# A change to a kernel

A Trainium2 kernel in Tile. Each change is traced through the code before it is run; then its result is given, and at the end why.

## The inputs

From the reference program:

~~~python
D_MODEL = 1024
BATCH = 1
SEQ = 256
DEPTH = 2
EPS = 1e-6
POOL_WINDOWS = (2, 4, 8, 16)
N_POOL_GROUPS = len(POOL_WINDOWS)
POOL_GROUP_DIM = D_MODEL // N_POOL_GROUPS
HEAD_DIM = 64
HEADS_PER_GROUP = D_MODEL // HEAD_DIM
DILATED_PATTERNS = ((128, 1), (512, 4), (2048, 16))
N_ATT_GROUPS = len(DILATED_PATTERNS)
N_HEADS_TOTAL = N_ATT_GROUPS * HEADS_PER_GROUP
Q_WIDTH = N_HEADS_TOTAL * HEAD_DIM
KV_WIDTH = 2 * Q_WIDTH
MERGED_WIDTH = HEADS_PER_GROUP * HEAD_DIM
QBLK = 128
NEG_INF = -1e30
N_BUCKETS = 32
MAX_EXACT = N_BUCKETS // 2
MAX_DISTANCE = 2048
D_FF_DENSE = ((8 * D_MODEL // 3 + 255) // 256) * 256
N_EXPERTS = 8
TOP_K = 2
D_FF_EXPERT = 7 * D_MODEL // 2
MOE_BLOCK = 256
N_A_LAYERS = DEPTH // 2
N_B_LAYERS = DEPTH - N_A_LAYERS
N_DENSE = (DEPTH + 1) // 2
N_MOE = DEPTH // 2
kernel_name = "yoco_pool_dilated_moe_hybrid"
_drawn_inputs = setup_inputs
def setup_inputs(seed: int = 0) -> dict:
    key = jax.random.key(seed)
    ks = jax.random.split(key, 20)
    def nrm(k, shape, fan_in):
        return jax.random.normal(k, shape, jnp.float32) * (fan_in ** -0.5)
    def gain(k, shape):
        return 1.0 + 0.05 * jax.random.normal(k, shape, jnp.float32)
    return {
        "x": jax.random.normal(ks[0], (BATCH, SEQ, D_MODEL), jnp.float32),
        "a_norm": gain(ks[1], (N_A_LAYERS, D_MODEL)),
        "a_proj": nrm(ks[2], (N_A_LAYERS, N_POOL_GROUPS, POOL_GROUP_DIM, POOL_GROUP_DIM), POOL_GROUP_DIM),
        "a_scale": gain(ks[3], (N_A_LAYERS, D_MODEL)),
        "kv_norm": gain(ks[4], (D_MODEL,)),
        "w_kv": nrm(ks[5], (D_MODEL, KV_WIDTH), D_MODEL),
        "b_norm": gain(ks[6], (N_B_LAYERS, D_MODEL)),
        "w_q": nrm(ks[7], (N_B_LAYERS, D_MODEL, Q_WIDTH), D_MODEL),
        "w_o": nrm(ks[8], (N_B_LAYERS, MERGED_WIDTH, D_MODEL), MERGED_WIDTH),
        "rel_bias": 0.5 * jax.random.normal(ks[9], (N_BUCKETS, N_HEADS_TOTAL), jnp.float32),
        "ffn_norm": gain(ks[10], (DEPTH, D_MODEL)),
        "dense_w_gate": nrm(ks[11], (N_DENSE, D_MODEL, D_FF_DENSE), D_MODEL),
        "dense_w_up": nrm(ks[12], (N_DENSE, D_MODEL, D_FF_DENSE), D_MODEL),
        "dense_w_down": nrm(ks[13], (N_DENSE, D_FF_DENSE, D_MODEL), D_FF_DENSE),
        "moe_router": nrm(ks[14], (N_MOE, D_MODEL, N_EXPERTS), D_MODEL),
        "moe_w_gate": nrm(ks[15], (N_MOE, N_EXPERTS, D_MODEL, D_FF_EXPERT), D_MODEL),
        "moe_w_up": nrm(ks[16], (N_MOE, N_EXPERTS, D_MODEL, D_FF_EXPERT), D_MODEL),
        "moe_w_down": nrm(ks[17], (N_MOE, N_EXPERTS, D_FF_EXPERT, D_MODEL), D_FF_EXPERT),
        "final_norm": gain(ks[18], (D_MODEL,)),
    }
def setup_inputs(seed=0):
    import zlib
    import numpy as np
    out = dict(_drawn_inputs(seed))
    spreads = {}
    factors = {'b_norm': 3.869}
    for name, (base, spread) in spreads.items():
        noise = np.random.default_rng([zlib.crc32(name.encode()), seed]).standard_normal(out[name].shape)
        drawn = base * np.exp(spread * noise) if base else spread * noise
        out[name] = __import__('jax').numpy.asarray(drawn.astype(out[name].dtype))
    for name, factor in factors.items():
        out[name] = (out[name] * factor).astype(out[name].dtype)
    return out
~~~

## The kernel

This version passes the check below. Parts that the changes do not touch are left out, as marked.

~~~python
import math
from contextlib import ExitStack
import numpy as np
import concourse.bacc as _bacc
import concourse.bass as bass
import concourse.tile as tile
from concourse import mybir
from concourse._compat import with_exitstack
from concourse.bass_utils import run_bass_kernel_spmd
F32 = mybir.dt.float32
F32R = mybir.dt.float32r
I32 = mybir.dt.int32
U32 = mybir.dt.uint32
AF = mybir.ActivationFunctionType
ALU = mybir.AluOpType
AX = mybir.AxisListType
# ... lines 17 to 22 stand in the diff
T = 256
D = 1024
NK = D // P
FF = 2816
NE = 8
FE = 3584
EPS = 1e-6
# ... lines 30 to 32 left out
NBUCKETS = 32
MAX_EXACT = 16
MAX_DISTANCE = 2048
A_NORM, A_SCALE, KV_NORM, B_NORM, FFN0, FFN1 = 0, 8, 16, 24, 32, 40
SEGS = 5
PHASES = 7
def shape_constants():
# ... lines 40 to 46 stand in the diff
        inside = (t[:, None] <= t[None, :]) & (t[:, None] > t[None, :] - w)
        cnt = np.minimum(t + 1, w).astype(np.float32)
        band[g] = inside.astype(np.float32) / cnt[None, :] - np.eye(T, dtype=np.float32)
    bands = np.concatenate([band[:, :P, :], band[:, P:, P:]], axis=2)
    bands = np.ascontiguousarray(bands.transpose(1, 0, 2))
    delta = (4 * (np.arange(P)[None, :] - 63) + np.arange(PHASES)[:, None] - 3).reshape(-1)
    n = np.maximum(delta, 0)
    nf = np.maximum(n, 1).astype(np.float32)
    large = MAX_EXACT + (np.log(nf / np.float32(MAX_EXACT)) / np.float32(math.log(MAX_DISTANCE / MAX_EXACT))
                         * np.float32(NBUCKETS - MAX_EXACT)).astype(np.int32)
    bucket = np.where(n < MAX_EXACT, n, np.minimum(large, NBUCKETS - 1))
    onehot = (np.arange(NBUCKETS)[:, None] == bucket[None, :]).astype(np.float32)
    mask = np.zeros((48, PHASES * P), np.float32)
    for g, (w, d) in enumerate(PATTERNS):
        ok = (delta >= 0) & (delta % d == 0) & (n // d <= w // d)
        mask[16 * g:16 * g + 16] = np.where(ok, 0.0, NEG)[None, :]
    return misc, bands, onehot, mask
@with_exitstack
def trunk(ctx, tc, x, a_norm, a_proj, a_scale, kv_norm, w_kv, b_norm, w_q, w_o, rel_bias,
          ffn_norm, w_gate, w_up, w_down, moe_router, moe_gate, moe_up, moe_down, final_norm,
# ... lines 67 to 71 left out
    moe_router, moe_gate, moe_up, moe_down = moe_router[0], moe_gate[0], moe_up[0], moe_down[0]
    cst = ctx.enter_context(tc.tile_pool(name="cst", bufs=1))
    small = ctx.enter_context(tc.tile_pool(name="small", bufs=2))
    rawp = ctx.enter_context(tc.tile_pool(name="rawp", bufs=RING))
    whp = ctx.enter_context(tc.tile_pool(name="whp", bufs=4))
    wlp = ctx.enter_context(tc.tile_pool(name="wlp", bufs=4))
    resid = ctx.enter_context(tc.tile_pool(name="resid", bufs=1))
    psA = ctx.enter_context(tc.tile_pool(name="psA", bufs=4, space=PSUM))
    psB = ctx.enter_context(tc.tile_pool(name="psB", bufs=4, space=PSUM))
    dpool = ctx.enter_context(tc.tile_pool(name="dpool", bufs=1, space=DRAM))
    def phase(name, bufs=1, side=None):
        c = ExitStack()
        return c, c.enter_context(tc.tile_pool(name=name, bufs=bufs, side=side, reuse_waits="tile"))
    def bankA(name):
        return psA.tile([P, 512], F32, tag="a", name=name)
    def bankB(name):
        return psB.tile([P, 512], F32, tag="b", name=name)
# ... lines 89 to 91 left out
    def later(n, fn, rank=1):
        serial[0] += 1
        pending.append((clock[0] + n, rank, serial[0], fn))
    def tick():
        clock[0] += 1
        while True:
            due = [p for p in pending if p[0] <= clock[0]]
            if not due:
                break
            due.sort(key=lambda p: p[:3])
            pending.remove(due[0])
            due[0][3]()
# ... lines 104 to 111 stand in the diff
    part_pools = [(whp, wlp)]
    turn = [0]
    def split(raw, name):
        rows, cols = raw.shape[1], raw.shape[2]
        hp_, lp_ = part_pools[turn[0] % len(part_pools)]
        turn[0] += 1
        h = hp_.tile([P, 1024], F32R, tag="wh", name=f"wh_{name}")[:, :rows * cols]
        l = lp_.tile([P, 1024], F32R, tag="wl", name=f"wl_{name}")[:, :rows * cols]
        hv = h.rearrange("p (k n) -> p k n", k=rows)
        lv = l.rearrange("p (k n) -> p k n", k=rows)
        nc.scalar.activation(hv, raw, AF.Copy)
        nc.vector.tensor_sub(lv, raw, hv.bitcast(F32))
        return hv, lv
    def mm3(o, terms, start, stop, weights_first):
        n = len(terms)
        for k, (wh, wl, xh, xl) in enumerate(terms):
            for m, xx in enumerate((xh, xl)):
                a, b = (wh, xx) if weights_first else (xx, wh)
                nc.tensor.matmul(o, a, b, start=start and k == 0 and m == 0, stop=False)
        for k, (wh, wl, xh, xl) in enumerate(terms):
            a, b = (wl, xh) if weights_first else (xh, wl)
# ... lines 133 to 174 stand in the diff
            def mm(wh, wl, j=j):
                mm3(outs(j), [(wh[:, k, :], wl[:, k, :], xh()[:, k, :], xl()[:, k, :]) for k in range(rows)],
                    start, stop, True)
            step(u, lambda raw, j=j: raw[:, :, j * P:(j + 1) * P], f"{name}_{j}", mm, post if j == 1 else None)
    misc = cst.tile([P, 3 * P], F32, name="misc")
    ident = misc[:, 0:P]
    tri = misc[:, P:2 * P]
    iota = misc[:, 2 * P:3 * P]
    vt = cst.tile([P, 48], F32, name="vt")
    ones = cst.tile([P, P], F32, name="ones")
    nc.vector.memset(ones, 1.0)
    mhalf = cst.tile([P, 2], F32, name="mhalf")
    nc.vector.memset(mhalf, -0.5)
    def rstd_of(ss, name):
        v = small.tile([P, 2], F32, tag="rv", name=f"rv_{name}")
        nc.vector.tensor_scalar(v, ss, 1.0 / D, EPS, op0=ALU.mult, op1=ALU.add)
        r = cst.tile([P, 2], F32, name=f"rstd_{name}")
        nc.gpsimd.tensor_tensor(r, v, mhalf, op=ALU.pow)
        return r
    def sum_squares(sq, name):
        sqs = small.tile([P, T], F32, tag="dg", name=f"sqs_{name}", bufs=1)
        nc.vector.tensor_reduce(sqs, sq.rearrange("p k t -> p t k"), axis=AX.X, op=ALU.add)
        return sqs
    def token_rstd(sqs, name):
        ps = bankB(f"ps_st_{name}")
        for i in range(2):
            nc.tensor.matmul(ps[:, i:i + 1], sqs[:, i * P:(i + 1) * P], ones[:, 0:1], start=True, stop=True)
        r = rstd_of(ps[:, 0:2], name)
        dg = small.tile([P, 2, P], F32, tag="dg", name=f"dg_{name}", bufs=1)
# ... lines 204 to 221 left out
    h2 = resid.tile([P, 2, D], F32, name="h2")
    sq = h2.rearrange("p i (k t) -> p (i k) t", t=T)
    hT_ctx, hp = phase("hp", side="right")
    hT = hp.tile([P, NK, T], F32, name="hT")
    px_ctx, xp = phase("xp")
# ... lines 227 to 233 left out
    for off, src in ((A_NORM, a_norm), (A_SCALE, a_scale), (KV_NORM, kv_norm), (B_NORM, b_norm)):
# ... lines 235 to 241 left out
    ss = small.tile([P, 2], F32, tag="ss", name="ss_x")
# ... lines 243 to 246 left out
    for k in range(NK):
        if k % 2 == 0:
            pt = bankB(f"ps_xT{k}")
# ... lines 250 to 299 left out
    def after_first():
# ... lines 301 to 303 left out
        fp = ff["ctx"].enter_context(tc.tile_pool(name="fp", bufs=1, reuse_waits="tile"))
        ff["t"] = ff["ctx"].enter_context(tc.tile_pool(name="ft", bufs=2, reuse_waits="tile"))
        ff["H"] = fp.tile([P, FF // P, T], F32R, name="hH")
        ff["L"] = fp.tile([P, FF // P, T], F32R, name="hL")
    def ffn_block(b):
        c0 = b * 256
        ps = {}
# ... lines 311 to 330 left out
            nc.vector.tensor_sub(ff["L"][:, 2 * b:2 * b + 2, :], u, hh.bitcast(F32))
# ... lines 332 to 339 left out
    def down_block(b):
        pd = {}
        def out(j):
            if j not in pd:
                pd[j] = bankA(f"ps_d{b}_{j}")
            return pd[j][:, :T]
        def done():
            for j in range(2):
                k = 2 * b + j
                nc.vector.tensor_add(hT[:, k, :], pd[j][:, :T], hT[:, k, :])
                gained_pair(ff["akH"], ff["akL"], hT[:, k, :], k, KV_NORM)
            for k in (2 * b, 2 * b + 1):
                nc.scalar.activation(sq[:, k, :], hT[:, k, :], AF.Square)
            if b == D // 256 - 1:
                st["sq"] = sum_squares(sq, "a")
                later(2, lambda: st.__setitem__("pair", token_rstd(st["sq"], "a")))
                later(3, lambda: st.__setitem__("rb", spread_rstd(st["pair"][1], "a")))
                later(6, residual_tokens)
        r0 = 0
        for rows in (8, 8, 6):
            project(w_down[r0 * P:(r0 + rows) * P, b * 256:(b + 1) * 256], rows,
                    lambda r0=r0, rows=rows: ff["H"][:, r0:r0 + rows, :],
                    lambda r0=r0, rows=rows: ff["L"][:, r0:r0 + rows, :],
                    out, r0 == 0, r0 + rows == FF // P, f"d{b}_{r0}", done if r0 + rows == FF // P else None)
            r0 += rows
    for b in range(D // 256):
        down_block(b)
    at_ctx = ExitStack()
# ... lines 368 to 380 stand in the diff
    def residual_tokens():
        for i in range(2):
            for q in range(2):
                pt = bankB(f"ps_h1{i}_{q}")
# ... lines 385 to 390 stand in the diff
        tb = av["ap"].tile([P, 4, SEGS, P], F32, tag="tb", name=f"tb{b}")
        tv = tb.rearrange("p h s c -> p (h s) c")
        for r in range(2):
            for rk in range(2):
                src = bass.AP(tensor=fd.tensor, offset=fd.offset + (4 * b * SEGS * 3 + r + rk) * P,
                              ap=[[1, 64], [3 * P, 4 * SEGS], [1, 64]])
                nc.scalar.dma_start(tv[r * 64:(r + 1) * 64, :, rk * 64:(rk + 1) * 64], src)
        return tb
    SEG_KEYS = (((0, 1), (0, 0), (1, 0), (2, 0)), ((0, 0), (2, 1), (1, 1), (0, 1)))
    def scores(b, h, i, tb, sm):
        nm = f"{b}_{h}_{i}"
        j, q0 = h // 2, 64 * (h % 2)
        pl = bankB(f"ps_l{nm}")
        for s, (g, kt) in enumerate(SEG_KEYS[i]):
            nc.tensor.matmul(pl[:, s * P:(s + 1) * P], kvT["q", g][q0:q0 + 64, j, i * P:(i + 1) * P],
                             kvT["k", g][q0:q0 + 64, j, kt * P:(kt + 1) * P], start=True, stop=True)
        lg = av["at"].tile([P, 512], F32, tag="lg", name=f"lg{nm}", bufs=4)
        mx = av["at"].tile([P, 2], F32, tag="mx", name=f"mx{nm}", bufs=4)
        sl = slice(0, 4) if i == 0 else slice(4, 0, -1)
        nc.vector.tensor_tensor_reduce(out=lg.rearrange("p (s c) -> p s c", s=4),
                                       in0=pl.rearrange("p (s c) -> p s c", s=4), in1=tb[:, h, sl, ::-1],
                                       op0=ALU.add, op1=ALU.max, scale=1.0, scalar=-3e38, accum_out=mx[:, 0:1])
        nc.vector.tensor_scalar(mx[:, 1:2], mx[:, 0:1], -1.0, None, op0=ALU.mult)
        nc.scalar.activation(lg, lg, AF.Exp, bias=mx[:, 1:2], accum_out=sm[:, i, h:h + 1])
        return lg
    def transpose_probs(b, h, i, lg):
        nm = f"{b}_{h}_{i}"
        pt = bankB(f"ps_pT{nm}")
        for c in range(4):
            nc.tensor.transpose(pt[:, c * P:(c + 1) * P], lg[:, c * P:(c + 1) * P], ident)
        prT = st["late"].tile([P, 512], F32, tag="prT", name=f"prT{nm}")
        nc.scalar.activation(prT, pt, AF.Copy)
        return prT
    def attend(b, h, i, prT, pU):
        o = pU[:, i * T + h * 64:i * T + (h + 1) * 64]
# ... lines 426 to 450 stand in the diff
                oh, ol = o["o"]
                for i in range(2):
                    pw = bankA(f"ps_o{b}_{n}_{i}")
                    mm3(pw, [(wh[:, k, :], wl[:, k, :], oh[:, k, i * P:(i + 1) * P], ol[:, k, i * P:(i + 1) * P])
# ... lines 455 to 460 stand in the diff
        c0 = b * 256
        cur = {"b": b, "probs": {}}
        def begin():
            cur["tb"] = bias_tile(b)
            cur["sm"] = av["at"].tile([P, 2, 4], F32, tag="sm", name=f"sm{b}")
            if prev is not None:
                def bank():
                    prev["U"] = bankB(f"ps_U{prev['b']}")
                later(1, bank)
                for n, (h, i) in enumerate(ITEMS):
                    later(1 + n * 3 // 4, lambda h=h, i=i: attend(prev["b"], h, i, prev["probs"][h, i], prev["U"]))
                later(8, lambda: prev.__setitem__("on", merged(prev["b"], prev["U"], prev["sm"])))
                later(10, lambda: prev.__setitem__("o", turn_merged(prev["b"], prev["on"])))
        then(begin)
        def key_query(g, nm, src, xs_):
            box = {}
            def out(j):
                if not box:
                    box["p"] = bankA(f"ps_{nm}{b}_{g}")
                return box["p"][:, j * T:(j + 1) * T]
            def done():
                if "rb" not in st:
                    later(2, done)
                    return
                rb2 = st["rb"].unsqueeze(1).to_broadcast([P, 2, T])
                dst = av["ap"].tile([P, 2, T], F32, tag=f"{nm}T{g}", name=f"{nm}T{b}_{g}")
                pkv = box["p"].rearrange("p (j t) -> p j t", j=2)
                if nm == "k":
                    nc.vector.tensor_mul(dst, pkv, rb2)
                else:
                    nc.vector.scalar_tensor_tensor(dst, pkv, 0.125, rb2, op0=ALU.mult, op1=ALU.mult)
                kvT[nm, g] = dst
# ... lines 493 to 499 left out
        def start_scores():
            def do_scores(h, i):
                lg = scores(b, h, i, cur["tb"], cur["sm"])
                later(1, lambda: cur["probs"].__setitem__((h, i), transpose_probs(b, h, i, lg)), 0)
            for n, (h, i) in enumerate(ITEMS):
                later(n // 2, lambda h=h, i=i: do_scores(h, i))
        then(start_scores)
        def values(g):
            v0 = 3 * D + g * D + c0
            u = unit(w_kv[:, v0:v0 + 256], NK, 256, f"v{b}_{g}")
            pv = {}
            def done():
                vv = av["ap"].tile([P, 2, T], F32, tag=f"v{g}", name=f"vv{b}_{g}")
                for i in range(2):
                    nc.scalar.activation(vv[:, i, :], pv[i][:, :T], AF.Copy, scale=st["pair"][0][:, i:i + 1])
                kvT["v", g] = vv
            for kh in range(2):
                def mm(wh, wl, kh=kh):
                    for i in range(2):
                        if kh == 0:
                            pv[i] = bankA(f"ps_v{b}_{g}_{i}")
                        ts = slice(i * P, (i + 1) * P)
                        mm3(pv[i][:, :T], [(wh[:, k, :], wl[:, k, :], ff["akH"][:, 4 * kh + k, ts],
                                            ff["akL"][:, 4 * kh + k, ts]) for k in range(4)],
                            kh == 0, kh == 1, False)
                step(u, lambda raw, kh=kh: raw[:, 4 * kh:4 * kh + 4, :], f"v{b}_{g}_{kh}", mm,
                     done if kh == 1 else None)
        for g in range(NG):
            values(g)
        return cur
# ... lines 530 to 633 stand in the diff
            for i in range(2):
                nc.tensor.matmul(px[:, c * P:(c + 1) * P], xm[:, i, k * P:(k + 1) * P], oh[:, i, :],
                                 start=(i == 0), stop=(i == 1))
        pxv = px.rearrange("p (c s) -> p c s", c=4)
# ... lines 638 to 644 stand in the diff
        nc.scalar.activation(ohT.rearrange("p i t -> p (i t)"), po[:, :T], AF.Copy)
    def moe_unit(src, acc, xs_, k0, start, stop, name, post=None):
        u = unit(src, 4, 512, name)
        for kk in range(2):
            def mm(wh, wl, kk=kk):
                xh, xl = xs_()
                c = k0 + 2 * kk
                mm3(acc(), [(wh[:, k, :], wl[:, k, :], xh[:, c + k, :], xl[:, c + k, :]) for k in range(2)],
                    start and kk == 0, stop and kk == 1, False)
            step(u, lambda raw, kk=kk: raw[:, 2 * kk:2 * kk + 2, :], f"{name}_{kk}", mm, post if kk == 1 else None)
# ... lines 655 to 662 stand in the diff
            pt = bankB(f"ps_hT{sfx}{e}_{b}")
            for c in range(4):
                nc.tensor.transpose(pt[:, c * P:(c + 1) * P], hs[:, c * P:(c + 1) * P], ident)
            ptv = pt.rearrange("p (c s) -> p c s", c=4)
            hh = hid["H"][:, 4 * b:4 * b + 4, :]
            nc.scalar.activation(hh, ptv, AF.Copy)
            nc.vector.tensor_sub(hid["L"][:, 4 * b:4 * b + 4, :], ptv, hh.bitcast(F32))
        def scatter(yH, yL, n, i):
            ohT = got()[3]
            pz = bankB(f"ps_z{sfx}{e}_{n}_{i}")
# ... lines 673 to 679 stand in the diff
            def acc(w):
                def f():
                    if w not in ps:
                        ps[w] = bankA(f"ps_m{w}{nm}")
# ... lines 684 to 690 stand in the diff
                later(TURN, lambda: turn_hidden(ps["h"], b))
            for w, src, fn in (("g", moe_gate, gate_done), ("u", moe_up, up_done)):
                for kh in range(2):
                    moe_unit(src[e, kh * 512:(kh + 1) * 512, b * 512:(b + 1) * 512], acc(w),
# ... lines 695 to 700 stand in the diff
        def down_half(n):
            box = {}
            def acc():
                if not box:
                    box["p"] = bankA(f"ps_y{sfx}{e}_{n}")
# ... lines 706 to 713 stand in the diff
                    later(2 + i, lambda i=i: scatter(yH, yL, n, i))
            for q in range(FE // 512):
                moe_unit(moe_down[e, q * 512:(q + 1) * 512, n * 512:(n + 1) * 512], acc,
                         lambda: (hid["H"], hid["L"]), 4 * q, q == 0, q == FE // 512 - 1,
# ... lines 718 to 739 stand in the diff
                g = onehots(e, late, "o")
                for q in range(2):
# ... lines 742 to 757 stand in the diff
        "final_norm"]
_CONSTS = ("misc", "band", "onehot", "mask")
def kernel(**inputs):
    arrays = {f"in_{n}_dram": np.ascontiguousarray(inputs[n]) for n in _INS}
    for n, c in zip(_CONSTS, shape_constants()):
        arrays[f"const_{n}_dram"] = c
# ... lines 764 to 766 left out
    out = nc.dram_tensor("out_0_dram", (1, T, D), F32, kind="ExternalOutput").ap()
# ... lines 768 to 772 left out
~~~

## The check

Each version is built for the chip and then run in the instruction-level simulator with its race detector on. The run must end, and the outputs must be finite and agree with the reference within bounds. A version can fail by a data race, a semaphore race, a deadlock, NaN or inf, wrong values, a read of memory that it has not written, or a refusal by the build. The simulator fills memory that was never written with NaN and refuses most reads of bytes that still belong to an earlier tile. Tile gives a tile its slot at its first write; tiles of one tag take their slots in the order in which the code first writes them, while other ready work may be reordered; a deadlock over slots is found when the kernel is built.

## Change 1, to the kernel above

~~~diff
--- before.py
+++ after.py
@@ -17,6 +17,7 @@
 PSUM = bass.MemoryType.PSUM
 DRAM = bass.MemoryType.DRAM
 RING = 9
+XTRA = 4
 AHEAD = 4
 TURN = 2
 P = 128
@@ -40,7 +41,7 @@
     misc = np.zeros((P, 3 * P), np.float32)
     misc[:, 0:P] = np.eye(P)
     misc[:, P:2 * P] = np.triu(np.ones((P, P)), 1)
-    misc[:, 2 * P:] = np.arange(P)[None, :]
+    misc[:, 2 * P:] = np.arange(1, P + 1)[None, :]
     t = np.arange(T)
     band = np.zeros((len(WINDOWS), T, T), np.float32)
     for g, w in enumerate(WINDOWS):
@@ -104,8 +105,8 @@
     def flush():
         while pending:
             tick()
-    def load(src, rows, cols, name):
-        raw = rawp.tile([P, 2048], F32, tag="raw", name=f"raw_{name}")
+    def load(src, rows, cols, name, pool):
+        raw = pool.tile([P, 2048], F32, tag="raw", name=f"raw_{name}")
         v = raw[:, :rows * cols].rearrange("p (k n) -> p k n", k=rows)
         nc.sync.dma_start(v, src.rearrange("(k p) n -> p k n", p=P))
         return v
@@ -133,42 +134,54 @@
             nc.tensor.matmul(o, a, b, start=False, stop=stop and k == n - 1)
     steps = []
     ahead = [2]
+    flow = {"reach": 0, "parts": {}, "now": 0}
     def step(raw_of, cut, name, mm, post=None):
         steps.append((raw_of, cut, name, mm, post))
     def then(fn):
         steps.append((None, None, None, fn, None))
     def unit(src, rows, cols, name):
         kept = []
-        def get():
+        def get(pool=None):
             if not kept:
-                kept.append(load(src, rows, cols, name))
+                kept.append(load(src, rows, cols, name, pool or rawp))
             return kept[0]
         return get
+    def prefetch(counts):
+        fresh = []
+        for raw_of in [e[0] for e in steps[flow["reach"]:] if e[0] is not None]:
+            if raw_of not in fresh:
+                fresh.append(raw_of)
+        for pool, n in counts:
+            for raw_of in fresh[:n]:
+                raw_of(pool)
+            del fresh[:n]
+    def split_ahead(want):
+        m = flow["now"]
+        while m < len(steps) and want >= 0:
+            raw_of, cut, name = steps[m][:3]
+            if raw_of is not None:
+                if m >= flow["reach"]:
+                    flow["parts"][m] = split(cut(raw_of()), name)
+                    flow["reach"] = m + 1
+                want -= 1
+            m += 1
     def run():
-        parts = {}
-        reach = 0
-        queue = list(steps)
-        steps.clear()
-        for n, (raw_of, cut, name, mm, post) in enumerate(queue):
+        n = 0
+        while n < len(steps):
+            raw_of, cut, name, mm, post = steps[n]
+            flow["now"] = n
             if raw_of is None:
                 mm()
-                continue
-            want = ahead[0]
-            m = n
-            while m < len(queue) and want >= 0:
-                if queue[m][0] is not None:
-                    if m >= reach:
-                        parts[m] = split(cut_of(queue[m]), queue[m][2])
-                        reach = m + 1
-                    want -= 1
-                m += 1
-            mm(*parts.pop(n))
-            tick()
-            if post is not None:
-                post()
+            else:
+                split_ahead(ahead[0])
+                mm(*flow["parts"].pop(n))
+                tick()
+                if post is not None:
+                    post()
+            n += 1
         flush()
-    def cut_of(entry):
-        return entry[1](entry[0]())
+        steps.clear()
+        flow.update(reach=0, now=0)
     def project(src, rows, xh, xl, outs, start, stop, name, post=None):
         u = unit(src, rows, 256, name)
         for j in range(2):
@@ -368,13 +381,19 @@
     av = {}
     def start_attention():
         ff["ctx"].close()
+        aqp = at_ctx.enter_context(tc.tile_pool(name="aqp", bufs=1, reuse_waits="tile"))
         ap = av["ap"] = at_ctx.enter_context(tc.tile_pool(name="ap", bufs=1, reuse_waits="tile"))
         av["at"] = at_ctx.enter_context(tc.tile_pool(name="at", bufs=2, reuse_waits="tile"))
-        av["aqH"] = ap.tile([P, NK, T], F32R, name="aqH")
-        av["aqL"] = ap.tile([P, NK, T], F32R, name="aqL")
+        av["one"] = ap
+        av["aqH"] = aqp.tile([P, NK, T], F32R, name="aqH")
+        av["aqL"] = aqp.tile([P, NK, T], F32R, name="aqL")
         for k in range(NK):
             later(1 + k // 4, lambda k=k: gained_pair(av["aqH"], av["aqL"], hT[:, k, :], k, B_NORM))
     then(start_attention)
+    wr = cst.tile([P, NK, NE], F32, name="wr")
+    def router_weights():
+        nc.scalar.dma_start(wr, moe_router.rearrange("(k p) e -> p k e", p=P))
+        nc.vector.tensor_mul(wr, wr, vt[:, FFN1:FFN1 + NK].unsqueeze(2).to_broadcast([P, NK, NE]))
     NG = len(PATTERNS)
     kvT = {}
     late_ctx = ExitStack()
@@ -385,6 +404,7 @@
                 for c in range(4):
                     nc.tensor.transpose(pt[:, c * P:(c + 1) * P], hT[:, 4 * q + c, i * P:(i + 1) * P], ident)
                 nc.scalar.activation(h2[:, i, q * 512:(q + 1) * 512], pt, AF.Copy)
+        router_weights()
         hT_ctx.close()
         st["late"] = late_ctx.enter_context(tc.tile_pool(name="late", bufs=8, side="right", reuse_waits="tile"))
     def bias_tile(b):
@@ -426,25 +446,25 @@
         for s, (g, kt) in enumerate(SEG_KEYS[i]):
             nc.tensor.matmul(o, prT[:, s * P:(s + 1) * P], kvT["v", g][:, kt, h * 64:(h + 1) * 64],
                              start=(s == 0), stop=(s == 3))
-    def merged(b, pU, sm):
+    def merged(b, pU, sm, pool=None):
         nc.vector.reciprocal(sm, sm)
-        on = av["at"].tile([P, 2, 4, 64], F32, tag="on", name=f"on{b}", bufs=1)
+        on = (pool or av["one"]).tile([P, 2, 4, 64], F32, tag="on", name=f"on{b}")
         nc.vector.tensor_mul(on, pU.rearrange("p (i h d) -> p i h d", i=2, h=4),
                              sm.unsqueeze(3).to_broadcast([P, 2, 4, 64]))
         return on
-    def turn_merged(b, on):
+    def turn_merged(b, on, pool=None):
         po = bankB(f"ps_oT{b}")
         uf = on.rearrange("p i h d -> p i (h d)")
         for j in range(2):
             for i in range(2):
                 nc.tensor.transpose(po[:, j * T + i * P:j * T + (i + 1) * P], uf[:, i, j * P:(j + 1) * P], ident)
         pov = po.rearrange("p (j t) -> p j t", j=2)
-        oh = av["at"].tile([P, 2, T], F32R, tag="oh", name=f"oh{b}", bufs=1)
-        ol = av["at"].tile([P, 2, T], F32R, tag="ol", name=f"ol{b}", bufs=1)
+        oh = (pool or av["one"]).tile([P, 2, T], F32R, tag="oh", name=f"oh{b}")
+        ol = (pool or av["one"]).tile([P, 2, T], F32R, tag="ol", name=f"ol{b}")
         nc.scalar.activation(oh, pov, AF.Copy)
         nc.vector.tensor_sub(ol, pov, oh.bitcast(F32))
         return oh, ol
-    def out_proj(b, o):
+    def out_proj(b, o, done=None):
         u = unit(w_o[b * 256:(b + 1) * 256, :], 2, D, f"o{b}")
         for n in range(2):
             def mm(wh, wl, n=n):
@@ -455,6 +475,8 @@
                              for k in range(2)], True, True, False)
                     hs = h2[:, i, n * 512:(n + 1) * 512]
                     nc.vector.tensor_add(hs, hs, pw)
+                    if done is not None:
+                        done(n, i)
             step(u, lambda raw, n=n: raw[:, :, n * 512:(n + 1) * 512], f"o{b}_{n}", mm)
     ITEMS = [(h, i) for h in range(4) for i in range(2)]
     def attention_block(b, prev):
@@ -530,104 +552,139 @@
     prev = None
     for b in range(4):
         prev = attention_block(b, prev)
+    mo = {}
+    mo_ctx = ExitStack()
+    rt_ctx = ExitStack()
+    def moe_pool(name, bufs, side, ctx=mo_ctx):
+        return ctx.enter_context(tc.tile_pool(name=name, bufs=bufs, side=side, reuse_waits="tile"))
     def last_merge():
         flush()
         pU = bankB("ps_U3")
         for h, i in ITEMS:
             attend(3, h, i, prev["probs"][h, i], pU)
-        prev["o"] = turn_merged(3, merged(3, pU, prev["sm"]))
+        late_ctx.close()
+        mp = mo["mp"] = moe_pool("mp", 1, "right")
+        on = merged(3, pU, prev["sm"], moe_pool("r0", 1, "right", rt_ctx))
+        at_ctx.close()
+        px_ctx.close()
+        rt = moe_pool("rt", 1, "right", rt_ctx)
+        xtra_ctx = mo["xtra"] = ExitStack()
+        xtra = moe_pool("xtra", XTRA, "left", xtra_ctx)
+        prev["o"] = turn_merged(3, on, rt)
+        grow = mo["grow"] = mp.tile([P, D], F32, name="grow")
+        nc.scalar.dma_start(grow, ffn_norm[1:2, :].to_broadcast([P, D]))
+        prefetch([(rawp, RING + 1), (xtra, XTRA)])
+        mo["xm"] = mp.tile([P, 2, D], F32, name="xm")
+        mo["h2T"] = rt.tile([P, NK, T], F32, name="h2T")
+        mo["sq"] = rt.tile([P, 512], F32, name="sq_m")
+        mo["ss"] = mp.tile([P, 2, 2], F32, name="ss_m")
+        for nm in ("sel", "both", "gat", "pos"):
+            mo[nm] = mp.tile([P, 2, NE], F32, name=nm)
     then(last_merge)
-    out_proj(3, prev)
-    with tc.manual_schedule():
-        run()
-    late_ctx.close()
-    at_ctx.close()
-    px_ctx.close()
-    mo_ctx, mp = phase("mp")
-    rt_ctx, rt = phase("rt")
-    frow = rt.tile([P, D], F32, name="frow")
-    nc.scalar.dma_start(frow, ffn_norm[1:2, :].to_broadcast([P, D]))
-    fin = mp.tile([P, D], F32, name="fin")
-    nc.scalar.dma_start(fin, final_norm.unsqueeze(0).to_broadcast([P, D]))
-    xm = mp.tile([P, 2, D], F32, name="xm")
-    ssm = small.tile([P, 2], F32, tag="ss", name="ss_m")
-    for i in range(2):
-        nc.scalar.activation(xm[:, i, :], h2[:, i, :], AF.Square, accum_out=ssm[:, i:i + 1])
-    rm = rstd_of(ssm, "m")
-    h2T = rt.tile([P, NK, T], F32, name="h2T")
-    for k in range(NK):
-        if k % 2 == 0:
-            pt = bankB(f"ps_h2T{k}")
-        for i in range(2):
-            o = (k % 2) * T + i * P
-            nc.tensor.transpose(pt[:, o:o + P], h2[:, i, k * P:(k + 1) * P], ident)
-        if k % 2 == 1:
-            nc.vector.tensor_copy(h2T[:, k - 1:k + 1, :], pt.rearrange("p (k t) -> p k t", k=2))
-    wr = rt.tile([P, NK, NE], F32, name="wr")
-    nc.scalar.dma_start(wr, moe_router.rearrange("(k p) e -> p k e", p=P))
-    nc.vector.tensor_mul(wr, wr, vt[:, FFN1:FFN1 + NK].unsqueeze(2).to_broadcast([P, NK, NE]))
-    pr = bankB("ps_route")
-    lgt = mp.tile([P, 2, NE], F32, name="lgt")
-    sel = mp.tile([P, 2, 2, NE], F32, name="sel")
-    both = mp.tile([P, 2, NE], F32, name="both")
-    gat = mp.tile([P, 2, NE], F32, name="gat")
-    for i in range(2):
-        for k in range(NK):
-            nc.tensor.matmul(pr[:, i * NE:(i + 1) * NE], h2T[:, k, i * P:(i + 1) * P], wr[:, k, :],
-                             start=(k == 0), stop=(k == NK - 1))
-    for i in range(2):
-        nc.vector.tensor_scalar(lgt[:, i, :], pr[:, i * NE:(i + 1) * NE], rm[:, i:i + 1], None, op0=ALU.mult)
-        top = small.tile([P, NE], F32, tag="top", name=f"top{i}")
-        idx = small.tile([P, NE], U32, tag="idx", name=f"idx{i}")
-        idf = small.tile([P, NE], F32, tag="idf", name=f"idf{i}")
-        nc.vector.max(top, lgt[:, i, :])
-        nc.vector.max_index(idx, top, lgt[:, i, :])
-        nc.vector.tensor_copy(idf, idx)
-        for c in range(2):
-            nc.vector.tensor_scalar(sel[:, i, c, :], iota[:, :NE], idf[:, c:c + 1], None, op0=ALU.is_equal)
-        nc.vector.tensor_add(both[:, i, :], sel[:, i, 0, :], sel[:, i, 1, :])
-        gv = small.tile([P, 4], F32, tag="gv", name=f"gv{i}")
-        nc.vector.tensor_sub(gv[:, 0:1], top[:, 1:2], top[:, 0:1])
-        nc.scalar.activation(gv[:, 1:2], gv[:, 0:1], AF.Exp)
-        nc.vector.tensor_scalar(gv[:, 2:3], gv[:, 1:2], 1.0, None, op0=ALU.add)
-        nc.vector.reciprocal(gv[:, 2:3], gv[:, 2:3])
-        nc.vector.tensor_mul(gv[:, 3:4], gv[:, 1:2], gv[:, 2:3])
-        nc.vector.tensor_scalar(gat[:, i, :], sel[:, i, 0, :], gv[:, 2:3], None, op0=ALU.mult)
-        nc.vector.scalar_tensor_tensor(gat[:, i, :], sel[:, i, 1, :], gv[:, 3:4], gat[:, i, :],
-                                       op0=ALU.mult, op1=ALU.add)
-    pc = bankB("ps_rank")
-    nc.tensor.matmul(pc[:, 0:NE], tri, both[:, 0, :], start=True, stop=True)
-    nc.tensor.matmul(pc[:, NE:2 * NE], tri, both[:, 1, :], start=True, stop=False)
-    nc.tensor.matmul(pc[:, NE:2 * NE], ones, both[:, 0, :], start=False, stop=True)
-    pos = mp.tile([P, 2, NE], F32, name="pos")
-    nc.vector.scalar_tensor_tensor(pos, pc[:, :2 * NE].rearrange("p (i e) -> p i e", i=2), 1.0, both,
-                                   op0=ALU.add, op1=ALU.mult)
-    nc.vector.tensor_scalar(pos, pos, -1.0, None, op0=ALU.add)
-    pn = bankB("ps_count")
-    for i in range(2):
-        nc.tensor.matmul(pn[:, :NE], ones, both[:, i, :], start=(i == 0), stop=(i == 1))
-    cnt = mp.tile([P, NE + 1], F32, name="cnt")
-    nc.vector.tensor_copy(cnt[:, :NE], pn[:, :NE])
-    nc.vector.tensor_reduce(cnt[:, NE:NE + 1], cnt[:, :NE], axis=AX.X, op=ALU.max)
-    cnt_i = mp.tile([P, NE + 1], I32, name="cnt_i")
-    nc.vector.tensor_copy(cnt_i, cnt)
-    for i in range(2):
-        nc.vector.scalar_tensor_tensor(xm[:, i, :], h2[:, i, :], rm[:, i:i + 1], frow,
-                                       op0=ALU.mult, op1=ALU.mult)
-    rt_ctx.close()
-    m2_ctx, mt = phase("mt", 2)
-    m3_ctx, more = phase("more", 2)
-    part_pools[:] = [(whp, wlp), (whp, wlp), (more, more)]
+    def turn_half(n, i):
+        pt = bankB(f"ps_h2T{n}_{i}")
+        for c in range(4):
+            nc.tensor.transpose(pt[:, c * P:(c + 1) * P], h2[:, i, n * 512 + c * P:n * 512 + (c + 1) * P], ident)
+        nc.scalar.activation(mo["h2T"][:, 4 * n:4 * n + 4, i * P:(i + 1) * P],
+                             pt.rearrange("p (c t) -> p c t", c=4), AF.Copy)
+    def gain_half(n, i):
+        sl = slice(n * 512, (n + 1) * 512)
+        nc.vector.tensor_mul(mo["xm"][:, i, sl], h2[:, i, sl], mo["grow"][:, sl])
+    def square_half(n, i, ss):
+        nc.scalar.activation(mo["sq"], h2[:, i, n * 512:(n + 1) * 512], AF.Square, accum_out=ss[:, n, i:i + 1])
+    def half_done(n, i):
+        if n == 0:
+            square_half(n, i, mo["ss"])
+            gain_half(n, i)
+        elif i == 0:
+            turn_half(0, 0)
+            turn_half(0, 1)
+    out_proj(3, prev, half_done)
+    def route():
+        mp = mo["mp"]
+        sel, both, gat, pos = (mo[k] for k in ("sel", "both", "gat", "pos"))
+        h2T, ss = mo["h2T"], mo["ss"]
+        pr = [bankB(f"ps_route{i}") for i in range(2)]
+        for i in range(2):
+            turn_half(1, i)
+        for i in range(2):
+            square_half(1, i, ss)
+        sst = small.tile([P, 2], F32, tag="ss", name="sst_m")
+        nc.vector.tensor_add(sst, ss[:, 0, :], ss[:, 1, :])
+        rm = mo["rm"] = rstd_of(sst, "m")
+        top, idf = [], []
+        for i in range(2):
+            for k in range(NK):
+                nc.tensor.matmul(pr[i][:, :NE], h2T[:, k, i * P:(i + 1) * P], wr[:, k, :],
+                                 start=(k == 0), stop=(k == NK - 1))
+            lg = small.tile([P, NE], F32, tag="lgt", name=f"lgt{i}")
+            nc.vector.tensor_copy(lg, pr[i][:, :NE])
+            top.append(small.tile([P, NE], F32, tag="top", name=f"top{i}"))
+            idx = small.tile([P, NE], U32, tag="idx", name=f"idx{i}")
+            idf.append(small.tile([P, NE], F32, tag="idf", name=f"idf{i}"))
+            nc.vector.max(top[i], lg)
+            nc.vector.max_index(idx, top[i], lg)
+            nc.vector.tensor_scalar(idf[i], idx, 1.0, None, op0=ALU.add)
+            nc.vector.tensor_scalar(sel[:, i, :], iota[:, :NE], idf[i][:, 0:1], None, op0=ALU.is_equal)
+            nc.vector.scalar_tensor_tensor(both[:, i, :], iota[:, :NE], idf[i][:, 1:2], sel[:, i, :],
+                                           op0=ALU.is_equal, op1=ALU.add)
+            gain_half(1, i)
+        pc = bankB("ps_rank")
+        nc.tensor.matmul(pc[:, 0:NE], tri, both[:, 0, :], start=True, stop=True)
+        nc.tensor.matmul(pc[:, NE:2 * NE], tri, both[:, 1, :], start=True, stop=False)
+        nc.tensor.matmul(pc[:, NE:2 * NE], ones, both[:, 0, :], start=False, stop=True)
+        nc.vector.scalar_tensor_tensor(pos, pc[:, :2 * NE].rearrange("p (i e) -> p i e", i=2), 1.0, both,
+                                       op0=ALU.add, op1=ALU.mult)
+        rt_ctx.close()
+        mo["m1"] = moe_pool("m1", 1, "right")
+        got.append(onehots(0, pos, ""))
+        for q in range(2):
+            gather(0, got[0], q, "")
+        pn = bankB("ps_count")
+        for i in range(2):
+            nc.tensor.matmul(pn[:, :NE], ones, both[:, i, :], start=(i == 0), stop=(i == 1))
+        cnt = mp.tile([P, NE + 1], F32, name="cnt")
+        nc.vector.tensor_copy(cnt[:, :NE], pn[:, :NE])
+        nc.vector.tensor_reduce(cnt[:, NE:NE + 1], cnt[:, :NE], axis=AX.X, op=ALU.max)
+        mo["cnt"] = mp.tile([P, NE + 1], I32, name="cnt_i")
+        nc.vector.tensor_copy(mo["cnt"], cnt)
+        for i in range(2):
+            gv = small.tile([P, 4], F32, tag="gv", name=f"gv{i}")
+            nc.vector.tensor_scalar(gv[:, 0:1], top[i][:, 1:2], top[i][:, 0:1], rm[:, i:i + 1],
+                                    op0=ALU.subtract, op1=ALU.mult)
+            nc.scalar.activation(gv[:, 1:2], gv[:, 0:1], AF.Exp)
+            nc.vector.tensor_scalar(gv[:, 2:3], gv[:, 1:2], 1.0, None, op0=ALU.add)
+            nc.vector.reciprocal(gv[:, 2:3], gv[:, 2:3])
+            nc.vector.tensor_mul(gv[:, 3:4], gv[:, 1:2], gv[:, 2:3])
+            nc.vector.tensor_sub(gv[:, 2:3], gv[:, 2:3], gv[:, 3:4])
+            nc.vector.tensor_scalar(gat[:, i, :], both[:, i, :], gv[:, 3:4], None, op0=ALU.mult)
+            nc.vector.scalar_tensor_tensor(gat[:, i, :], sel[:, i, :], gv[:, 2:3], gat[:, i, :],
+                                           op0=ALU.mult, op1=ALU.add)
+        ahead[0] = AHEAD
+    def open_rest():
+        mo["xtra"].close()
+        mo["m2"] = moe_pool("m2", 2, "left")
+        more = moe_pool("more", 2, "left")
+        part_pools[:] = [(whp, wlp), (whp, wlp), (more, more)]
+        nc.scalar.dma_start(mo["grow"], final_norm.unsqueeze(0).to_broadcast([P, D]))
+    got = []
+    then(route)
     def onehots(e, slot, sfx):
-        oh = mt.tile([P, 2, P], F32, tag="oh", name=f"oh{sfx}{e}")
-        for i in range(2):
-            nc.vector.tensor_scalar(oh[:, i, :], iota, slot[:, i, e:e + 1], None, op0=ALU.is_equal)
-        xeH = mt.tile([P, NK, P], F32R, tag="xeH", name=f"xeH{sfx}{e}")
-        xeL = mt.tile([P, NK, P], F32R, tag="xeL", name=f"xeL{sfx}{e}")
-        ohT = mt.tile([P, 2, P], F32R, tag="ohT", name=f"ohT{sfx}{e}")
-        return oh, xeH, xeL, ohT
+        m1 = mo["m1"]
+        oh = m1.tile([P, 2, P], F32, tag="oh", name=f"oh{sfx}{e}")
+        oh1 = m1.tile([P, 2, P], F32, tag="oh1", name=f"oh1{sfx}{e}")
+        for i in range(2):
+            nc.vector.tensor_scalar(oh[:, i, :], iota, slot[:, i, e:e + 1], mo["rm"][:, i:i + 1],
+                                    op0=ALU.is_equal, op1=ALU.mult)
+        for i in range(2):
+            nc.vector.tensor_scalar(oh1[:, i, :], iota, slot[:, i, e:e + 1], None, op0=ALU.is_equal)
+        xeH = m1.tile([P, NK, P], F32R, tag="xeH", name=f"xeH{sfx}{e}")
+        xeL = m1.tile([P, NK, P], F32R, tag="xeL", name=f"xeL{sfx}{e}")
+        ohT = m1.tile([P, 2, P], F32R, tag=f"ohT{e % 2}", name=f"ohT{sfx}{e}")
+        return oh, xeH, xeL, ohT, oh1
     def gather(e, got, q, sfx):
-        oh, xeH, xeL, ohT = got
+        oh, xeH, xeL = got[:3]
+        xm = mo["xm"]
         px = bankB(f"ps_x{sfx}{e}_{q}")
         for c in range(4):
             k = 4 * q + c
@@ -638,7 +695,7 @@
         nc.scalar.activation(xeH[:, 4 * q:4 * q + 4, :], pxv, AF.Copy)
         nc.vector.tensor_sub(xeL[:, 4 * q:4 * q + 4, :], pxv, xeH[:, 4 * q:4 * q + 4, :].bitcast(F32))
     def turn_onehots(e, got, sfx):
-        oh, ohT = got[0], got[3]
+        oh, ohT = got[4], got[3]
         po = bankB(f"ps_oh{sfx}{e}")
         for i in range(2):
             nc.tensor.transpose(po[:, i * P:(i + 1) * P], oh[:, i, :], ident)
@@ -655,8 +712,8 @@
     def expert(e, got, sfx, next_expert=None):
         hid = {}
         def begin():
-            hid["H"] = mt.tile([P, FE // P, P], F32R, tag="heH", name=f"heH{sfx}{e}", bufs=1)
-            hid["L"] = mt.tile([P, FE // P, P], F32R, tag="heL", name=f"heL{sfx}{e}", bufs=1)
+            hid["H"] = mo["m1"].tile([P, FE // P, P], F32R, tag="heH", name=f"heH{sfx}{e}")
+            hid["L"] = mo["m1"].tile([P, FE // P, P], F32R, tag="heL", name=f"heL{sfx}{e}")
             later(3, lambda: turn_onehots(e, got(), sfx))
         then(begin)
         def turn_hidden(hs, b):
@@ -673,7 +730,7 @@
             nc.tensor.matmul(pz, ohT[:, i, :], yH, start=True, stop=False)
             nc.tensor.matmul(pz, ohT[:, i, :], yL, start=False, stop=True)
             hsl = h2[:, i, n * 512:(n + 1) * 512]
-            nc.vector.scalar_tensor_tensor(hsl, pz, gat[:, i, e:e + 1], hsl, op0=ALU.mult, op1=ALU.add)
+            nc.vector.scalar_tensor_tensor(hsl, pz, mo["gat"][:, i, e:e + 1], hsl, op0=ALU.mult, op1=ALU.add)
         def hidden_block(b):
             nm = f"{sfx}{e}_{b}"
             ps = {}
@@ -684,7 +741,7 @@
                     return ps[w]
                 return f
             def gate_done():
-                hs = ps["h"] = mt.tile([P, 512], F32, tag="hs", name=f"hs{nm}")
+                hs = ps["h"] = mo["m1"].tile([P, 512], F32, tag=f"hs{b % 2}", name=f"hs{nm}")
                 nc.scalar.activation(hs, ps["g"], AF.Silu)
             def up_done():
                 nc.vector.tensor_mul(ps["h"], ps["h"], ps["u"])
@@ -695,6 +752,8 @@
                              lambda: (got()[1], got()[2]), 4 * kh, kh == 0, kh == 1, f"m{w}{nm}_{kh}",
                              fn if kh == 1 else None)
         for b in range(FE // 512):
+            if e == 0 and b == 4 and not sfx:
+                then(open_rest)
             hidden_block(b)
         if next_expert is not None:
             then(next_expert)
@@ -706,8 +765,8 @@
                 return box["p"]
             def done():
                 py = box["p"]
-                yH = mt.tile([P, 512], F32R, tag="yH", name=f"yH{sfx}{e}_{n}")
-                yL = mt.tile([P, 512], F32R, tag="yL", name=f"yL{sfx}{e}_{n}")
+                yH = mo["m2"].tile([P, 512], F32R, tag="yH", name=f"yH{sfx}{e}_{n}")
+                yL = mo["m2"].tile([P, 512], F32R, tag="yL", name=f"yL{sfx}{e}_{n}")
                 nc.scalar.activation(yH, py, AF.Copy)
                 nc.vector.tensor_sub(yL, py, yH.bitcast(F32))
                 for i in range(2):
@@ -718,22 +777,26 @@
                          f"md{sfx}{e}_{n}_{q}", done if q == FE // 512 - 1 else None)
         for n in range(2):
             down_half(n)
-    got = [onehots(0, pos, "")]
-    for q in range(2):
-        gather(0, got[0], q, "")
     for e in range(NE):
         def next_expert(e=e):
-            got.append(onehots(e + 1, pos, ""))
+            got.append(onehots(e + 1, mo["pos"], ""))
             for q in range(2):
                 later(4 + 3 * q, lambda q=q: gather(e + 1, got[e + 1], q, ""))
         expert(e, lambda e=e: got[e], "", next_expert if e + 1 < NE else None)
-    ahead[0] = AHEAD
     with tc.manual_schedule():
         run()
+    cnt_i = mo["cnt"]
+    sso = mo["mp"].tile([P, 2, 2], F32, name="ss_o")
+    sqo = mo["m1"].tile([P, 512], F32, tag="hs0", name="sq_o")
+    def final_squares():
+        for n in range(2):
+            for i in range(2):
+                nc.scalar.activation(sqo, h2[:, i, n * 512:(n + 1) * 512], AF.Square, accum_out=sso[:, n, i:i + 1])
+    final_squares()
     top_count = nc.values_load(cnt_i[0:1, NE:NE + 1], min_val=0, max_val=T)
     with tc.If(top_count > P):
-        late = mp.tile([P, 2, NE], F32, name="late")
-        nc.vector.tensor_scalar(late, pos, -float(P), None, op0=ALU.add)
+        late = mo["mp"].tile([P, 2, NE], F32, name="late")
+        nc.vector.tensor_scalar(late, mo["pos"], -float(P), None, op0=ALU.add)
         for e in range(NE):
             count = nc.values_load(cnt_i[0:1, e:e + 1], min_val=0, max_val=T)
             with tc.If(count > P):
@@ -742,16 +805,17 @@
                     gather(e, g, q, "o")
                 expert(e, lambda g=g: g, "o")
                 run()
-    sso = small.tile([P, 2], F32, tag="ss", name="ss_o")
+        final_squares()
+    sst = small.tile([P, 2], F32, tag="ss", name="sst_o")
+    nc.vector.tensor_add(sst, sso[:, 0, :], sso[:, 1, :])
+    ro = rstd_of(sst, "o")
+    xo = mo["xm"]
     for i in range(2):
-        nc.scalar.activation(xm[:, i, :], h2[:, i, :], AF.Square, accum_out=sso[:, i:i + 1])
-    ro = rstd_of(sso, "o")
-    for i in range(2):
-        nc.vector.scalar_tensor_tensor(xm[:, i, :], h2[:, i, :], ro[:, i:i + 1], fin, op0=ALU.mult, op1=ALU.mult)
+        nc.vector.scalar_tensor_tensor(xo[:, i, :], h2[:, i, :], ro[:, i:i + 1], mo["grow"],
+                                       op0=ALU.mult, op1=ALU.mult)
         for r in range(2):
-            nc.sync.dma_start(out.rearrange("(m i r) d -> i r m d", i=2, r=2)[i, r], xm[r * 64:(r + 1) * 64, i, :])
-    m3_ctx.close()
-    m2_ctx.close()
+            eng = nc.sync if r == 0 else nc.scalar
+            eng.dma_start(out.rearrange("(m i r) d -> i r m d", i=2, r=2)[i, r], xo[r * 64:(r + 1) * 64, i, :])
     mo_ctx.close()
 _INS = ["x", "a_norm", "a_proj", "a_scale", "kv_norm", "w_kv", "b_norm", "w_q", "w_o", "rel_bias", "ffn_norm",
         "dense_w_gate", "dense_w_up", "dense_w_down", "moe_router", "moe_w_gate", "moe_w_up", "moe_w_down",
~~~

### Trace

1. Hunks in order.
- `XTRA = 4` is added. `misc[:, 2 * P:]` becomes 1..128.
- `load` and `get` take a pool. `flow`, `prefetch`, `split_ahead` and a live `run` replace the queue copy.
- `aqH/aqL` move to `aqp`. `on`, `oh`, `ol` move to `ap` (one buffer), or to a pool passed in. `wr` moves to `cst`.
- `out_proj` gets a `done` hook. `last_merge` closes `late`, `at`, `px` and opens `mp`, `r0`, `rt` (right) and `xtra` (left).
- `route` becomes a step. It writes `sel`, `both`, `pos`, `gat`, `cnt` and opens `m1`.
- `onehots` folds `rm` into `oh` and adds `oh1`. `ohT{e % 2}` and `hs{b % 2}` are tags of `m1` with one buffer. `yH/yL` go to `m2`.
- `open_rest` closes `xtra`, then opens `m2` and `more`.
- The tail adds `sqo` (tag `hs0` of `m1`), `sso` and two calls of `final_squares`. `xm` stays the output staging.

2. Index base. Does the shifted `iota` agree with every user? `idf` is `idx + 1`, so expert 0 compares 1 with `iota[0] = 1`. `pos` is `(rank + 1) * both`: 0 for an unselected token, which matches nothing in 1..128, and 1 for the first selected one. `late = pos - 128` puts token 129 at 1. This closes.

3. Router arithmetic. `lg` lacks `rm`, but a positive per-token factor keeps the order. `gv0 = (top1 - top0) * rm` restores the difference. `gat = both*gv3 + sel*(gv2-gv3)` gives `gv2` for the first choice and `gv3` for the second. `xm = h2 * grow` lacks `rm`, and `oh` supplies it through `op1=ALU.mult`. The scatter uses `oh1`, without `rm`: `turn_onehots` takes `got[4]`. Both pointer scalars of `oh` are F32, so they have the same dtype, as the Trainium skill's vector-engine page requires of two scalars in one instruction.

4. Producers. `half_done` runs for (0,0), (0,1), (1,0), (1,1). It squares and gains half 0, and turns half 0 at (1,0). `route` turns, squares and gains half 1. All four `ss_m` columns and all of `h2T` and `xm` are therefore written before they are read. `wr` is filled in `residual_tokens`. `grow` is reloaded in `open_rest`, after `gain_half(1, 1)`.

5. Steps and `prefetch`. At the last value step `split_ahead(2)` covers that step, `o3_0` and `o3_1`, so `reach` is past `o3_1`. `fresh` begins with expert 0's gate unit. Ten loads go to `rawp`, which has 9 slots. Does the tenth load hang? It needs unit 0's slot, freed by the splits of steps 0 and 1. Those run while `o3_0` and `o3_1` are processed, and need only load 0 and `wh` slots: three live parts against four. Only the sync queue, with the four `xtra` loads, stands behind the tenth load, and no split of unit 0 needs them. With other ready work free to proceed, no cycle exists. If `manual_schedule` imposed one global code order the tenth load could not get a slot, but its semantics are not in the printed lines. This stays a risk, not a finding.

6. `xtra` lifetime. Units 10..13 lie in hidden blocks 2 and 3 (four units per block). `open_rest` comes before block 4, whose first unit is 16. Their splits precede the close.

7. Pool order. On the right, `late` is closed, then `mp`, `r0`, `rt` are stacked; `rt_ctx.close()` pops `rt` and `r0`, and `m1` follows. On the left, `at`, `ap`, `aqp`, then `xp` are popped, then `xtra`, then `m2` and `more`. `sm` is last used in `merged`, before `at_ctx.close()`. The nesting holds. The full SBUF sum cannot be formed, because some `cst` tiles are left out. The expert phase holds about 44 + 32 + 12 KiB of `m1`, `xtra` and `mp`, against about 60 + 16 + 12 KiB before.

8. PSUM B banks in `route`. First writes come in the order two `turn_half`, `pr[0]`, `pr[1]`, then `pc`. Each earlier bank is evacuated without needing a later one, so four buffers suffice.

9. Single buffers in `m1`, main loop. `onehots(e+1)` runs after the hidden steps of e: `oh[e]`, `oh1[e]` and `xeH/xeL[e]` have had their last readers by then. `ohT` alternates by parity, and the scatter of e that spills into e+1 uses the other tag. `hs0` for b=2 comes after `turn_hidden` of b=0, which is due TURN = 2 ticks after `up_done`. b=6 is followed by b=0 of the next expert, a whole down pass later. No cycle is found here.

10. The tail shares tag `hs0`. `sqo = mo["m1"].tile([P, 512], F32, tag="hs0", name="sq_o")`. The pool is `moe_pool("m1", 1, "right")`, one slot for `hs0`. The first `final_squares()` writes `sqo`, so it takes that slot. When is the slot released? After the last accessor of `sqo`. Is the first call the last accessor? No: inside `with tc.If(top_count > P):`, after the expert loop, `final_squares()` stands again and writes the same `sqo`.

11. What lies between the two calls? In the `If`, `expert(e, lambda g=g: g, "o")` and `run()`. For b=0 `gate_done` executes `mo["m1"].tile([P, 512], F32, tag=f"hs{b % 2}", ...)`, again tag `hs0`, and its `AF.Silu` is the first write. That write needs the slot of `sqo`, which is kept for the second `final_squares()`.

12. Can the second `final_squares()` move ahead of that write? It reads `h2[:, i, n * 512:(n + 1) * 512]`, which `scatter` updates through `hsl`. `scatter` needs `yH`, which needs the down projection of `hid["H"]`, which comes from `turn_hidden(ps["h"], b)`, and that reads the very `hs0` tile that is waiting. The data dependency fixes the order. The cycle is: Silu into `hs0` waits for the release of `sqo`; the release waits for the second squares; those wait for scatter; scatter waits for Silu.

13. Does it matter that with 256 tokens and top-2 of 8 the branch is probably not taken? The body is traced and scheduled at build time regardless of the runtime count, and the slot must be assigned there. The previous code had no such tile: its squares went into `xm` after the `If`.

14. Remaining tail. `sso` and `late` in `mp` have their own names. `xm` is overwritten as `xo` only after the last gather. The store through `nc.scalar` is a plain DMA on a queue that already carries loads.

15. Weighing. Arithmetic, producers and pool nesting close. The ten loads into nine slots are a possible problem only. The `hs0` cycle exists on any order of the printed dependencies and is met when the slots are assigned, before any simulation. The forecast is a deadlock over slots found by the build.

Verdict before the run: it deadlocks (chance of passing: 14 in 100).

### Result

The version deadlocked.

~~~text
DeadlockException: Deadlock detected!
Tile hso0_0_14429 (needed by I-14326, BassTileConditionalBlock from kernel.py::802) is waiting for a slot of tag 'hs0' of pool 'm1' (bufs=1); all of that tag's slots are held by sq_o_14290.
If the tiles on a line above must be live at the same time, raise bufs= for their tag or give some of them another tag.
  line 832, in kernel: with tile.TileContext(nc) as tc:
~~~

## Trying a fix

Steps 10 to 12 found this fault. `sq_o_14290` holds the one slot of tag `hs0` in pool `m1`, and `hso0_0_14429`, inside the conditional block of line 802, waits for it. A repair must end that tile before the block; a fresh tile for each `final_squares` call does so without more SBUF.

~~~diff
--- before.py
+++ after.py
@@ -788,10 +788,10 @@
     cnt_i = mo["cnt"]
     sso = mo["mp"].tile([P, 2, 2], F32, name="ss_o")
-    sqo = mo["m1"].tile([P, 512], F32, tag="hs0", name="sq_o")
-    def final_squares():
+    def final_squares(sfx):
+        sqo = mo["m1"].tile([P, 512], F32, tag="hs0", name=f"sq_o{sfx}")
         for n in range(2):
             for i in range(2):
                 nc.scalar.activation(sqo, h2[:, i, n * 512:(n + 1) * 512], AF.Square, accum_out=sso[:, n, i:i + 1])
-    final_squares()
+    final_squares("")
     top_count = nc.values_load(cnt_i[0:1, NE:NE + 1], min_val=0, max_val=T)
     with tc.If(top_count > P):
@@ -806,5 +806,5 @@
                 expert(e, lambda g=g: g, "o")
                 run()
-        final_squares()
+        final_squares("o")
     sst = small.tile([P, 2], F32, tag="ss", name="sst_o")
     nc.vector.tensor_add(sst, sso[:, 0, :], sso[:, 1, :])
~~~

The first scratch tile now ends with the four squares before the branch, so `hso0_0` can take the slot; the second tile is first written after the last expert's `hs0` tile has been read. No tag or byte is added. The remaining risk is a fault in the simulation that the build stop hid, such as a race in the rewritten expert phase or a wrong value. The arithmetic of the trace closes, so a pass is likely. Chance of passing: 85 in 100.

The patched version passed the check.

The pass confirms that the build now assigns every slot and that the outputs agree; the patched version was not run on a chip. The output does not show whether the overflow branch was taken, so the values of the second `final_squares` are not confirmed separately. The patch cures the fault for the check. It gives up nothing of the change: the first squares still stand before the branch. The code shows no second place of this slip. Ending the tile before the block is one repair and not, as the try says, the only one: a tag of its own would also break the cycle, for 2 KiB more per partition.

## Why change 1 failed

The deciding rule is that a tile keeps its slot until all its accessors are done, and a later call that writes the same tile object is one of them. It comes from Tile's release rule; the message confirms the holder. Before the change no scratch tile spanned the branch: the final squares ran once, after the `If`, and wrote into `xm`, which has its own place in `mp`.

On a chip. The build stops while the instructions are being ordered, so no program exists and nothing reaches a chip.

The trace in hindsight. The forecast of a deadlock was right, and steps 10 to 12 decided it. The message names the waiting party as the conditional block that needs `hso0_0`; the Silu of step 12 is its first writer inside.

Recounted: `m1` holds 44 KiB, `xtra` 32, and blocks 2 and 3 hold units 8 to 15, so 10 to 13 fall there.

Step 5 left ten loads into nine slots open, resting on unprinted semantics of `manual_schedule`. The patched version keeps `prefetch([(rawp, RING + 1), (xtra, XTRA)])` and passes, so that doubt closes. The full space sum of step 7, open for left-out lines, closes the same way.

To carry over. When a scratch tile shares a tag, find the last accessor of that one tile object, and look at which tiles of the tag are first written before it, an untaken `If` body included. If one of them finds no free slot and the last accessor can only run after it, the build deadlocks. A fresh tile for each use or another tag breaks the cycle.
